# A change to a kernel

A Trainium2 kernel in raw Bass. Each change is traced through the code before it is run; then its result is given, and at the end why.

## The inputs

From the reference program:

~~~python
D_MODEL = 1024
BATCH = 1
SEQ = 512
DEPTH = 2
DEC_BATCH = 8
DEC_SEQ = 1
PAST_LEN = 4096
PAGE_SIZE = 128
D_MIX = D_MODEL
N_MIXERS = 4
W_GROUP = D_MIX // N_MIXERS
N_HEADS = 4
HEAD_DIM = W_GROUP // N_HEADS
GDN_CONV = 4
SC_CONV = 3
GLA_RANK = 16
GLA_NORMALIZER = 16.0
CHUNK = 64
D_FF = 2816
N_EXPERTS = 8
TOP_K = 2
D_FF_EXPERT = 1408
N_DENSE = (DEPTH + 1) // 2
N_MOE = DEPTH // 2
EPS = 1e-6
N_STATE = 7
SPLIT_SIZES = (
    [W_GROUP] * 4 + [N_HEADS] * 2 +
    [W_GROUP] * 4 + [N_HEADS] * 2 +
    [W_GROUP] * 3 +
    [W_GROUP] * 4 + [GLA_RANK]
)
D_IN = sum(SPLIT_SIZES)
kernel_name = 'hybrid_mlstm_gdn_conv_gla_step'
~~~

The reference program's inputs, by name, type and shape:

~~~text
x_prompt: float32 [1, 512, 1024]
x_sample: float32 [8, 1, 1024]
state_mlstm_C: float32 [2, 8, 4, 64, 64]
state_mlstm_n: float32 [2, 8, 4, 64]
state_mlstm_m: float32 [2, 8, 4]
state_gdn_S: float32 [2, 8, 4, 64, 64]
state_gdn_conv: float32 [2, 8, 3, 768]
state_sc_conv: float32 [2, 8, 2, 256]
state_gla_S: float32 [2, 8, 4, 64, 64]
w_in: float32 [2, 1024, 3872]
g_mix: float32 [2, 1024]
mlstm_b_i: float32 [2, 4]
mlstm_b_f: float32 [2, 4]
mlstm_norm: float32 [2, 256]
gdn_conv_w: float32 [2, 768, 4]
gdn_a_log: float32 [2, 4]
gdn_dt_bias: float32 [2, 4]
gdn_norm: float32 [2, 256]
sc_conv_w: float32 [2, 256, 3]
gla_w_gate: float32 [2, 16, 256]
gla_b_gate: float32 [2, 256]
gla_norm: float32 [2, 256]
w_out: float32 [2, 1024, 1024]
g_ffn: float32 [2, 1024]
ffn_w_gate: float32 [1, 1024, 2816]
ffn_w_up: float32 [1, 1024, 2816]
ffn_w_down: float32 [1, 2816, 1024]
moe_w_router: float32 [1, 1024, 8]
moe_b_router: float32 [1, 8]
moe_w_gate: float32 [1, 8, 1024, 1408]
moe_w_up: float32 [1, 8, 1024, 1408]
moe_w_down: float32 [1, 8, 1408, 1024]
g_final: float32 [1024]
~~~

## The kernel

This version passes the check below. Parts that the changes do not touch are left out, as marked.

~~~python
from contextlib import ExitStack
import numpy as np
import concourse.bass as bass
from concourse import mybir
F32 = mybir.dt.float32
F32R = mybir.dt.float32r
ALU = mybir.AluOpType
ACT = mybir.ActivationFunctionType
AX = mybir.AxisListType
P = 128
D = 1024
KT = D // P
T, NB = 512, 8
TOK = T + NB
HALF = TOK // 2
LAYERS = 2
HEADS, DH = 4, 64
# ... lines 18 to 22 left out
GEXP, GF = 10, 11
# ... lines 24 to 31 left out
ZU, OU = 31, 8
OK1, OQ = 6, 4
OW = OU + OU // OQ
# ... lines 35 to 37 left out
RAW, SPLIT = 3, 2
RAW_E, SPLIT_E = 6, 3
UNITS = [ZU + OW + 2 * EU, ZU + OW + EXPERTS * EU]
KCH, KSC = 4, 3
CW = T + KCH - 1 + NB * KCH + 1
# ... lines 43 to 55 left out
for _name, _w in (("ident", 128), ("neg", 128), ("tri", 128), ("lvl", 896), ("bones", 128), ("ones", 256),
# ... lines 57 to 61 left out
def constants():
# ... lines 63 to 70 left out
    put("lvl", np.stack(lv, 1).astype(np.float32))
    put("bones", (s // DH == t // DH).astype(np.float32))
    put("ones", np.broadcast_to(np.arange(2 * P) // DH != 2, (P, 2 * P)).astype(np.float32))
# ... lines 74 to 86 left out
    put("one", np.ones((P, 1), np.float32))
# ... lines 88 to 99 left out
def build(nc, A, O):
    with ExitStack() as ctx:
        def sb(name, shape, dt=F32, stack=ctx):
            return stack.enter_context(nc.sbuf_tensor("sb_" + name, shape, dt))
        X = sb("x", [P, KT, TOK])
        normed = ExitStack()
        Hhi, Hlo = sb("h_hi", [P, KT, TOK], F32R, normed), sb("h_lo", [P, KT, TOK], F32R, normed)
        normed.close()
        more = ExitStack()
        Whi3, Wlo3 = sb("w_hi3", [P, GF * P], F32R, more), sb("w_lo3", [P, GF * P], F32R, more)
        Wraw3 = sb("w_raw3", [P, RAW_E - RAW, GF * P], stack=more)
        SGG, AFG = sb("sgg", [P, 2, CAP], stack=more), sb("afg", [P, 2, CAP], stack=more)
        rest = sb("rest", [P, 2 * KT * TOK - (RAW_E - RAW + 2) * GF * P - 4 * CAP], stack=more)
        ctx.enter_context(more)
        Wraw = sb("w_raw", [P, RAW, GF * P])
        Whi, Wlo = sb("w_hi", [P, SPLIT, GF * P], F32R), sb("w_lo", [P, SPLIT, GF * P], F32R)
        con = sb("con", [P, CONW])
        par = sb("par", [P, PARW])
        mixers = ExitStack()
        Y = sb("y", [P, KT, TOK], stack=mixers)
        GA = sb("ga", [P, 6 * CW + 2 * TOK], stack=mixers)
        GB = sb("gb", [P, 8, TOK], stack=mixers)
        S = sb("s", [P, 14522], stack=mixers)
        mixers.close()
        ffn = ExitStack()
# ... lines 125 to 136 stand in the diff
        HG, AG = sb("hg", [P, KT, 2, CAP], F32R, experts), sb("ag", [P, GF, 2, CAP], F32R, experts)
        yt = sb("yt", [P, KT * CAP], stack=experts)
        YT = yt[:, :].rearrange("p (k t) -> p k t", k=KT)
        SelG = sb("sel_g", [P, NT, CAP], F32R, experts)
        HROW = sb("h_row", [P, 2, D], stack=experts)
        KEY, KC = sb("key", [P, NT, 8], stack=experts), sb("key_col", [P, NT], stack=experts)
        GH, GE = sb("gate_parts", [P, NT, 8, 2], F32R, experts), sb("gate_e", [P, NT, 4], F32R, experts)
        GC, GCN = sb("gate_col", [P, 2], stack=experts), sb("gate_next", [P, 2], stack=experts)
        IDX = sb("slot_token", [P, 2], mybir.dt.uint32, experts)
        ADR = sb("token_slot", [P, NT, 2], mybir.dt.uint32, experts)
        NI, BEAT = sb("turns", [1, 1], mybir.dt.int32, experts), sb("beat", [1, 1], stack=experts)
        RWG = sb("router_w", [P, KT, EXPERTS], stack=experts)
        RST, SS = sb("rs_tok", [P, NT], stack=experts), sb("ss_tok", [P, NT], stack=experts)
        RC = sb("router_c", [P, 4, NT], stack=experts)
# ... lines 151 to 156 left out
        experts.close()
# ... lines 158 to 160 left out
        YCD = nc.dram_tensor("rows_c", (LAYERS, P, 2 * TOK), F32, kind="Internal").ap()
        PS = ctx.enter_context(nc.psum_tensor("ps", [P, 8, 512], F32))
        sem = {}
# ... lines 164 to 166 left out
        new("a_ord", "af_v", "ahi_a", "at_v", "beta_p", "conv_v", "ct_g", "da_a", "dec_v", "down_v", "dx_p",
# ... lines 168 to 175 left out
            "selg_v", "sglu_v", "silu_a", "silu_g", "so_a", "so_g", "sq2_a", "sq_a",
            "ssilu_a", "ssq_p", "st_v", "stail_a", "state_d", "stored", "stored_g", "sums_v", "tail_a", "tq_a",
            "tq_p", "tr_p", "turns_v", "unit_done", "up_p", "uw_p", "uw_v", "v_ord", "vn_v", "vp_a", "w_hi", "w_lo",
            "wo_add", "xm_a", "xt0_v", "xtr_p", "xtu_v", "xu_v", "y_p", "ys_a", "yt_v", "z_evac", "z_p", "zero_g", "zt_p")
        new(*[f"w_raw{i}" for i in range(RAW_E)])
        new("load_x0", "load_x1", "ssum_v", "xtk_p", "xtk_v", "htk_a", "idx_v", "hrow_d", "yrow_a", "ys_d",
            "beat_g", "final_v", "final_a", "y_stored", "r1_d", "r2_d", "slot_v")
        count = dict.fromkeys(sem, 0)
        def inc(ins, name):
            ins.then_inc(sem[name], 1)
            count[name] += 1
            return ins
# ... lines 188 to 197 left out
        ident, ones, bones, tri, neg = cn("ident"), cn("ones"), cn("bones"), cn("tri"), cn("neg")
        lvl = cn("lvl").rearrange("p (l t) -> p l t", l=7)
        ones, onesh = ones[:, 0:P], [ones[:, DH + DH * h:DH + DH * h + P] for h in range(2)]
# ... lines 201 to 208 left out
        def cut(o, *shape):
            n = int(np.prod(shape))
            v = S[:, o:o + n]
# ... lines 212 to 234 left out
        CB = GA[:, 0:6 * CW].rearrange("p (j w) -> p j w", j=6)
        GZ = GA[:, 6 * CW:].rearrange("p (j w) -> p j w", j=2)
# ... lines 237 to 268 left out
            return ap.rearrange("p (a b) -> p a b", a=2)
        SQ4 = [cut(R0 + o, TOK) for o in (0, TOK, 5 * TOK, 6 * TOK)]
        SQ8 = [cut(R0 + TOK * k, TOK) for k in range(KT)]
# ... lines 272 to 282 stand in the diff
            if u < ZU + OW:
                return OK1 if ZU <= u < ZU + OU else KT
            return KT if (u - ZU - OW) % EU < 2 * GF else GF
        UB = [0, UNITS[0]]
        E0 = UB[1] + ZU + OW
# ... lines 288 to 292 left out
            return it * (EU // RAW_E) + (i // RAW_E + ((E0 + j) // RAW + 1 if j < RAW else 1))
        def split_e(i):
# ... lines 295 to 305 stand in the diff
        OO = [("o", i) for i in range(OU)]
        END = [("o2", 0)] + [(s, m) for m in range(1, OU) for s in ("sq", "o2")] + [("sq", OU), "rnf"]
# ... lines 308 to 335 left out
        def _(sp):
# ... lines 337 to 342 left out
            for l in range(LAYERS):
                for i in range(ZU):
                    load(UB[l] + i, (KT, (UB[l] + i) % RAW), A["wz"][l, ZSEQ[i]])
                for i in range(OU):
                    u = UB[l] + ZU + i
                    load(u, (OK1, u % RAW), A["wo"][l, i, :, 0:OK1 * P])
                for i in range(OU // OQ):
                    u = UB[l] + ZU + OU + i
                    sp.wait_ge(sem["w_lo"], u - RAW + 1)
                    sp.dma_start(Wraw[:, u % RAW, 0:KT * P].rearrange("p (m n) -> p m n", m=OQ),
                                 A["wo"][l, OQ * i:OQ * i + OQ, :, OK1 * P:KT * P].rearrange("m p n -> p m n")).then_inc(sem[f"w_raw{u % RAW}"], 16)
                base = UB[l] + ZU + OW
# ... lines 355 to 365 left out
                else:
                    def load_e(it, i, src):
                        if isinstance(it, int) and i < RAW_E:
                            if i < RAW:
                                sp.wait_ge(sem["w_lo"], E0 + i - RAW + 1)
                            elif i == RAW:
                                sp.wait_ge(sem["unit_done"], E0)
# ... lines 373 to 395 left out
        def _(pool):
            for a, b in (CON["ones"], (CON["eps"][0], CON["one"][1])):
# ... lines 398 to 419 left out
                pool.wait_ge(sem["stored"], stored[0])
                inc(pool.memset(SMZ, 0.0), "so_g")
# ... lines 422 to 428 stand in the diff
                        pool.dma_start(flat[c], S[:, 1024:1024 + EXPERTS * ROUNDS * CAP * D // (16 * P)]).then_inc(sem["ys_d"], 16)
                    pool.wait_ge(sem["ys_d"], ZD)
                    pool.wait_ge(sem["down_v"], KT * DENSE)
                pool.dma_start(par[:, :], A["par"][l]).then_inc(sem["load_par"], 16)
                if l == 0:
# ... lines 434 to 436 left out
                    for a, b in ((0, CON["ones"][0]), (CON["ones"][1], CON["eps"][0]), (CON["one"][1], CONW)):
                        pool.dma_start(con[:, a:b], A["con"][:, a:b]).then_inc(sem["load_con"], 16)
                inc(pool.memset(S[:, R0 + 4160:R0 + 5720], 0.0), "zero_g")
                inc(pool.memset(CB[:, :, 0:KCH - 1], 0.0), "zero_g")
                inc(pool.memset(CB[:, :, CW - 1:CW], 0.0), "zero_g")
                for j in range(6):
                    pool.dma_start(CB[:, j, T + KCH - 1:CW - 1].rearrange("p (b w) -> p b w", w=KCH)[:, :, 0:KCH - 1],
# ... lines 444 to 455 left out
                inc(pool.memset(S[:, 2176:4608], 0.0), "zero_g")
# ... lines 457 to 463 left out
                inc(pool.memset(S[:, 0:2176], 0.0), "zero_g")
# ... lines 465 to 497 left out
            def step(before):
                pool.wait_ge(sem["beat_g"], before + 1)
                pool.tensor_tensor(BEAT[0:1, :], cn("one", slice(0, 1)), cn("one", slice(0, 1)), ALU.mult).then_inc(sem["beat_g"], 1)
# ... lines 501 to 531 left out
        def _(pe):
            def mm(out, lhsT, rhs, start=True, stop=True):
                return pe.matmul(out, lhsT, rhs, start=start, stop=stop, skip_group_check=True)
            def first_two(g, banks, fresh):
                split = [split_place(g + u, KT) for u in range(2)]
                for k in range(KT):
                    pe.wait_ge(sem["h_lo"], fresh + k + 1)
                    for (whi, wlo), bank in zip(split, banks):
                        for h in range(2):
                            out, t = bank[:, h, :], slice(h * HALF, (h + 1) * HALF)
                            w = slice(k * P, (k + 1) * P)
                            mm(out, whi[:, w], Hhi[:, k, t], k == 0, False)
                            mm(out, whi[:, w], Hlo[:, k, t], False, False)
                            last = mm(out, wlo[:, w], Hhi[:, k, t], False, k == KT - 1)
                        if k == KT - 1:
                            inc(last, "unit_done")
            def unit(g, banks, k, hi, lo, last_tile=None, fresh=None, tiles=None):
                whi, wlo = split_place(g, k)
                for i in range(k):
                    j = tiles[i] if tiles else i
                    if last_tile is not None and j == k - 1:
                        pe.wait_ge(sem["glu_v"], last_tile)
                    if fresh is not None:
                        pe.wait_ge(sem["h_lo"], fresh + i + 1)
                    for h in range(2):
                        out, t = banks[:, h, :], slice(h * HALF, (h + 1) * HALF)
                        w = slice(j * P, (j + 1) * P)
                        mm(out, whi[:, w], hi[:, j, t], i == 0, False)
                        mm(out, whi[:, w], lo[:, j, t], False, False)
                        last = mm(out, wlo[:, w], hi[:, j, t], False, i == k - 1)
                return last
# ... lines 563 to 569 stand in the diff
                    if p == 0:
                        pe.wait_ge(sem["w_lo"], g + 2)
# ... lines 572 to 578 stand in the diff
                if m == 1:
                    W(pe, "dec_v", l, 3)
                if m >= 2:
                    W(pe, "wo_add", l, m - 1)
                g = UB[l] + ZU + m
                pe.wait_ge(sem["w_lo"], g + 1)
                inc(unit(g, slot(m % 2), OK1, Hhi, Hlo, fresh=None if m else l * 24 + 8, tiles=OTILES), "unit_done")
            def o2(l, m):
                W(pe, "wo_add", l, OU + m - 1)
                g = UB[l] + ZU + OU + m // OQ
                s, banks = g % SPLIT, slot(m % 2)
                pe.wait_ge(sem["w_lo"], g + 1)
                for i in range(KT - OK1):
                    if m == 0:
                        pe.wait_ge(sem["h_lo"], l * 24 + 8 + OK1 + i + 1)
                    a = ((m % OQ) * (KT - OK1) + i) * P
                    for h in range(2):
                        out, t = banks[:, h, :], slice(h * HALF, (h + 1) * HALF)
                        mm(out, Whi[:, s, a:a + P], Hhi[:, OK1 + i, t], i == 0, False)
                        mm(out, Whi[:, s, a:a + P], Hlo[:, OK1 + i, t], False, False)
                        last = mm(out, Wlo[:, s, a:a + P], Hhi[:, OK1 + i, t], False, i == KT - OK1 - 1)
                inc(last, "unit_done" if m % OQ == OQ - 1 else "od_p")
            def ssq(n):
                if n == 0:
                    for j in range(KT // 2):
                        pe.wait_ge(sem["ssum_v"], j + 1)
                        for h in range(2):
                            last = mm(PS[:, 4 + h, 0:HALF], ones, square(0, 2 * j)[:, h * HALF:(h + 1) * HALF],
# ... lines 607 to 615 stand in the diff
                if m:
                    pe.wait_ge(sem["xtk_v"], m)
                for i in range(NT):
                    last = pe.transpose(PS[0:TT, 4 + i // 4, (i % 4) * P:(i % 4) * P + P], X[:, m, i * TT:(i + 1) * TT], ident)
                inc(last, "xtk_p")
                if m == 0:
                    pe.wait_ge(sem["slot_v"], 1)
                for h in range(2):
                    last = mm(PS[0:8, 6 + h, 0:HALF], RWG[:, m, :], X[:, m, h * HALF:(h + 1) * HALF], m == 0, m == KT - 1)
# ... lines 625 to 631 stand in the diff
            def tq(l):
                W(pe, "rows_v", l)
                W(pe, "rex_a", l)
# ... lines 635 to 638 left out
            def pair_bc(lo, hi_, rows, at, name):
                for hp in range(2):
                    for h in range(2):
                        last = mm(M[2 * hp + h][:, 0:HALF], ehp[lo:hi_, hp, :], rows[lo:hi_, h * HALF:(h + 1) * HALF])
                inc(last, name)
            def head_sums(src, name):
                for j in range(2):
                    for h in range(2):
                        last = mm(M[2 * j + h][:, 0:HALF], bones, src[:, j, h * HALF:(h + 1) * HALF])
# ... lines 648 to 664 left out
            def glog(l, head):
# ... lines 666 to 668 left out
                elif head == 2:
# ... lines 670 to 872 left out
            for l in range(LAYERS):
# ... lines 874 to 902 left out
                def group(e, first):
# ... lines 904 to 917 left out
                    for m in range(KT):
# ... lines 919 to 923 left out
                        inc(unit(e * EU + base + 2 * GF + m, slot(DOWN_SLOT[m]), GF, Ahi, Alo,
                                 e * GF + GF if m == 0 else None), "unit_done")
# ... lines 926 to 928 left out
            base = UB[1] + ZU + OW
            def narrow(i, bank, k, parts, last_tile=None):
                whi, wlo = split_e(i)
                for j in range(k):
# ... lines 933 to 935 left out
                    mm(PS[:, bank, 0:2 * CAP], whi[:, w], parts[:, j, :, :].rearrange("p w n -> p (w n)"), j == 0, False)
                    last = mm(PS[:, bank, 0:CAP], wlo[:, w], parts[:, j, 0, :], False, j == k - 1)
                return last
            def key(it):
                pe.wait_ge(sem["selg_v"], it + 1)
                for s in range(2):
                    for i in range(NT):
                        last = mm(PS[0:ST_, 6, 4 * s:4 * s + 4], SelG[0:TT, i, s * ST_:(s + 1) * ST_], GE[0:TT, i, :],
                                  i == 0, i == NT - 1)
                inc(last, "key_p")
            def turned(it):
                pe.wait_ge(sem["hrow_d"], it * 32 + 32)
                for k in range(KT):
                    for s in range(2):
                        a = (k % 3) * CAP + s * ST_
                        last = pe.transpose(PS[:, k // 3, a:a + ST_], HROW[0:ST_, s, k * P:(k + 1) * P], ident[0:ST_, 0:ST_])
                    if k in (2, 5, 7):
                        inc(last, "hg_p")
            def rows_out(it):
                pe.wait_ge(sem["yt_v"], it * KT + KT)
                pe.wait_ge(sem["gc_v"], it + 2)
                for s in range(2):
                    for m in range(KT):
                        last = pe.transpose(PS[0:ST_, (6 if s == 0 else 4) + m // 4, (m % 4) * P:(m % 4) * P + P],
                                            YT[:, m, s * ST_:(s + 1) * ST_], ident)
                    inc(last, "tr_p")
            def turn(it, before=None):
                for f in range(GF):
# ... lines 964 to 968 left out
                    for j in range(2):
                        i = 2 * f + j
                        pe.wait_ge(sem["w_lo"], it * EU + (base + i + 1))
                        inc(narrow(i, 2 * j + f % 2, KT, HG), "unit_done")
# ... lines 973 to 978 left out
                for m in range(KT):
# ... lines 980 to 985 left out
                    elif m >= 2:
                        pe.wait_ge(sem["yt_v"], it * KT + (m - 1))
                    inc(narrow(2 * GF + m, 4 + m % 2, GF, AG, it * GF + GF if m == 0 else None), "unit_done")
# ... lines 989 to 996 left out
            for i in range(NT):
# ... lines 998 to 1000 left out
                elif i == 4:
                    pe.wait_ge(sem["final_v"], 4 * NT + 1)
                    pe.wait_ge(sem["final_a"], NT + 3)
                for k in range(KT):
                    last = mm(PS[:, 2 * (i % 4) + k // 4, (k % 4) * TT:(k % 4 + 1) * TT], XTK[0:TT, i, k * P:(k + 1) * P],
# ... lines 1006 to 1008 left out
        def _(act):
            def split_at(g):
# ... lines 1011 to 1023 stand in the diff
                u = ZSEQ[p]
                if p == 0:
                    table("sigmoid_and_others")
# ... lines 1027 to 1033 stand in the diff
                    W(act, "zero_g", l, 3)
                    act.wait_ge(sem["load_par"], 16 * (l + 1))
                    act.activation(halves(ri), ps[0:4], ACT.Identity, bias=pr("gate_b", slice(0, 4)))
                    act.activation(halves(rf), ps[32:36], ACT.Identity, bias=pr("gate_b", slice(32, 36)))
# ... lines 1038 to 1043 stand in the diff
                    act.activation(CB[:, j, 3 + HALF:3 + T], ps[:, 1, 0:T - HALF], ACT.Copy)
                    ex(CB[:, j, T + KCH - 1:CW - 1].rearrange("p (b w) -> p b w", w=KCH)[:, :, KCH - 1],
                       ps[:, 1, T - HALF:HALF], ACT.Copy, "z_evac")
                elif u < 9:
                    ex(halves(GZ[:, u - 7, :]), ps, ACT.Copy, "z_evac")
                elif u < 17:
                    if u == 9:
                        W(act, "sc_v", l)
                    elif u == 13:
                        W(act, "zero_g", l, 5)
                    ex(halves(GB[:, u - 9, :]), ps, ACT.Copy, "z_evac", scale=DH ** -0.5 if u in (11, 12) else 1.0)
                elif u < 25:
                    if u == 17:
                        W(act, "dec_v", l, 1)
                    elif u == 23:
                        W(act, "hn_v", l, 3)
                    ex(halves(LA[:, u - 17, :]), ps, ACT.Copy, "z_evac", scale=DH ** -0.5 if u < 19 else 1.0)
                else:
# ... lines 1062 to 1064 left out
                    ex(halves(GB[:, u - 25, :]), ps, ACT.Copy, "z_evac")
            def sq(l, n, k):
                if n == 0:
                    act.wait_ge(sem[f"load_x{2 * k // KT}"], 8 * KT)
                elif n % 2:
                    W(act, "wo_add", l, OU + k + 1)
                else:
                    act.wait_ge(sem["down_v"], KT * (DENSE - 1) + k + 1)
                if n and k >= 4:
                    act.wait_ge(sem["ssum_v"], sums_before(n) + max(k - 4, 1))
                ex(square(n, k), X[:, k, :], ACT.Square, "sq_a")
            def rn(l, n):
# ... lines 1077 to 1084 stand in the diff
                ex(RS, RS, ACT.Exp, "rs_a", scale=-0.5)
                for k in range(KT):
                    act.wait_ge(sem["h_f"], n * KT + k + 1)
                    if k == 0:
                        act.wait_ge(sem["unit_done"], UB[l] + (0 if n % 2 == 0 else ZU + OW))
                    ex(Hhi[:, k, :], TH[:, k % 2, :], ACT.Copy, "h_hi")
# ... lines 1091 to 1114 left out
            def gtail(l):
# ... lines 1116 to 1118 left out
                for j in range(6):
                    last = act.activation(TAIL[:, j, 3:27].rearrange("p (b w) -> p b w", w=3),
                                          CB[:, j, T + KCH - 1:CW - 1].rearrange("p (b w) -> p b w", w=KCH)[:, :, 1:4],
                                          ACT.Copy)
                inc(last, "tail_a")
            def silu(l, part):
                js = slice(4, 6) if part else slice(0, 4)
                table("silu_and_others")
                W(act, "conv_v", l, 24 if part else 16)
                own(act, "tail_a")
                ex(CB[:, js, 0:T], CY[:, js, 0:T], ACT.Silu, "silu_a")
                ex(CB[:, js, T:TOK], CY[:, js, T + KCH - 1:CV:KCH], ACT.Silu, "silu_a")
# ... lines 1131 to 1143 stand in the diff
                ex(ls[i].rearrange("p (a b) -> p a b", a=4), PS[:, 4:8, 0:HALF], ACT.Ln, "ln2_a", bias=EPSC)
                if i:
                    own(act, "ln2_a")
# ... lines 1147 to 1167 left out
            def qe(l):
                W(act, "qe_p", l)
                ex(EGB.rearrange("p j w -> p (j w)").rearrange("p (a b) -> p a b", a=4), PS[:, 4:8, 0:HALF],
# ... lines 1171 to 1192 left out
                    ex(OL[:, :, T:TOK], SM[:, 6, :].rearrange("p (h b) -> p h b", h=2), ACT.Copy, "o_a")
            def hna(l, i):
                o_, sq = ((OG, SQG), None, (OL, SQL))[i]
# ... lines 1196 to 1202 stand in the diff
                name = "hsq_a" if i == 1 else "a_ord"
                ex(sf.rearrange("p (a b) -> p a b", a=4), PS[:, 4:8, 0:HALF], ACT.Ln, name, scale=1.0 / DH,
                   bias=0.0 if i == 1 else EPSC)
                own(act, name)
                ex(sf, sf, ACT.Exp, "hrs_a", scale=-0.5)
            def gate(l, i):
                own(act, "z_evac")
                if i == 1:
# ... lines 1211 to 1216 stand in the diff
                    W(act, "mbc_p", l, i + 1)
                    ex(dst.rearrange("p j w -> p (j w)").rearrange("p (a b) -> p a b", a=4), PS[:, 4:8, 0:HALF],
                       ACT.Copy, "mbc_a")
# ... lines 1220 to 1238 left out
            def mout(l):
                W(act, "out_p", l, 4)
                ex(DA[:, :, 0:T], PS[:, 6:8, :], ACT.Abs, "da_a")
                ex(OM[:, :, 0:T], PS[:, 4:6, :], ACT.Copy, "da_a")
# ... lines 1243 to 1252 left out
            def lga(l):
                W(act, "lg_p", l)
                W(act, "dec_v", l, 2)
                for hp in range(2):
                    a = PAR["gla_b"][0] + hp
                    ex(halves(GG[:, hp, :]), PS[:, 4 + 2 * hp:6 + 2 * hp, 0:HALF], ACT.Identity, "lsp_a", bias=par[:, a:a + 1])
# ... lines 1259 to 1299 left out
            def yhi(l, part):
                if part == 0:
                    act.wait_ge(sem["unit_done"], UB[l] + ZU)
                elif part == 1:
                    act.wait_ge(sem["state_d"], l * 80 + 80)
                else:
                    W(act, "hn_v", l, 6 if part == 2 else 9)
                for k in OTILES[2 * part:2 * part + 2]:
# ... lines 1308 to 1316 stand in the diff
                act.wait_ge(sem["ssq_p"], 2 * LAYERS)
                ex(RST[0:TT, :], PS[0:TT, 0, 0:NT], ACT.Ln, scale=1.0 / D, bias=EPSC[0:TT, :])
# ... lines 1319 to 1323 left out
                for i in range(NT):
                    ex(HTK[0:TT, i, :], XTK[0:TT, i, :], ACT.Copy, "htk_a", scale=RST[0:TT, i:i + 1])
# ... lines 1326 to 1331 stand in the diff
                         lga=lga, lgb=lgb, lk=lk, ltok=ltok, lst=lst, lsub=lsub, yhi=yhi)
            for l in range(LAYERS):
                for step in ORDER_A:
# ... lines 1335 to 1337 left out
                    elif name == "rnm":
                        rn(l, 2 * l)
                    elif name == "rnf" and l == 0:
                        rn(l, 2 * l + 1)
                    elif name == "gout":
                        outs(l, 0, OG)
                    elif name == "lout":
                        outs(l, 2, OL)
                    elif name in STEPS:
# ... lines 1347 to 1349 left out
                base = ZU + OW
                act.wait_ge(sem["stored_g"], 1)
                def group(e, last):
                    def split_next(i):
                        split_at(base + e * EU + i + 2)
                    for f in range(GF):
                        if e or f:
                            split_next(2 * f)
                        act.wait_ge(sem["unit_done"], e * EU + (base + 2 * f + 1))
                        ex(halves(SG[:, f % 2, :]), slot(1 - f % 2), ACT.Silu, "silu_g")
# ... lines 1360 to 1370 stand in the diff
            base = UB[1] + ZU + OW
            def split_turn(it, i):
# ... lines 1373 to 1376 left out
                act.wait_ge(sem["unit_done"], it * EU + (base + i - SPLIT_E + 1))
                inc(act.activation(split_e(i)[0][:, 0:n], raw[:, 0:n], ACT.Copy), "w_hi")
            def turned(it):
                for k in range(KT):
                    act.wait_ge(sem["hg_p"], it * 3 + (k // 3 + 1))
                    g = PAR["g_ffn"][0] + k
                    ex(HG[:, k, 0, :], PS[:, k // 3, (k % 3) * CAP:(k % 3 + 1) * CAP], ACT.Copy, "hgh_a", scale=par[:, g:g + 1])
            def rows_out(it):
                act.wait_ge(sem["ys_d"], it * 32 + HXD)
                act.wait_ge(sem["slot_v"], it + 2)
                for s in range(2):
                    act.wait_ge(sem["tr_p"], it * 2 + (s + 1))
                    b = 6 if s == 0 else 4
                    ex(YROW[0:ST_, s, :].rearrange("p (a b) -> p a b", a=2), PS[0:ST_, b:b + 2, :], ACT.Copy, "yrow_a",
# ... lines 1391 to 1407 left out
            split_turn(0, -1)
            turned(0)
# ... lines 1410 to 1415 stand in the diff
                inc(act.activation(R2[0:TT, i, :], XTK[0:TT, i, :], ACT.Square), "final_a")
            act.wait_ge(sem["final_v"], 3 * NT)
# ... lines 1418 to 1420 left out
            for i in range(NT):
                act.wait_ge(sem["xtk_p"], KT + i + 1)
                for k in range(4, KT):
                    a = PAR["g_final"][0] + k
                    last = act.activation(YO[:, k, i * TT:(i + 1) * TT], PS[:, 2 * (i % 4) + 1, (k % 4) * TT:(k % 4 + 1) * TT],
# ... lines 1426 to 1428 left out
        def _(dve):
            def split_at(g):
                l = int(g >= UB[1])
                k = kind_of(g - UB[l])
                hi, lo = split_place(g, k)
                dve.wait_ge(sem["w_hi"], g + 1)
                inc(dve.tensor_tensor(lo, Wraw[:, g % RAW, 0:k * P], hi.bitcast(F32), ALU.subtract), "w_lo")
# ... lines 1436 to 1447 left out
            def z(l, p):
                if p:
# ... lines 1450 to 1457 stand in the diff
                else:
                    W(dve, "od_p", l, m + 1 - m // OQ)
                W(dve, "wo_add", l, m + 1)
                tt(halves(X[:, m, :]), slot(m % 2), halves(X[:, m, :]), ALU.add, "wo_add")
                if l and m == 0:
# ... lines 1463 to 1470 stand in the diff
                    dve.wait_ge(sem["stored_g"], LAYERS)
                cp(XTK[0:TT, 0:4, m * P:(m + 1) * P], PS[0:TT, 4, :].rearrange("p (i d) -> p i d", i=4))
                cp(XTK[0:TT, 4, m * P:(m + 1) * P], PS[0:TT, 5, 0:P], "xtk_v")
            def sq(n, k):
                total = square_sum(n)
# ... lines 1476 to 1482 stand in the diff
                    tt(total, square(n, 0) if k == 1 else total, square(n, k), ALU.add, "ssum_v")
            def rn(l, n):
# ... lines 1485 to 1492 stand in the diff
                def low(k):
                    dve.wait_ge(sem["h_hi"], l * 24 + (0 if n % 2 == 0 else 16) + k + 1)
                    tt(Hlo[:, k, :], TH[:, k % 2, :], Hhi[:, k, :].bitcast(F32), ALU.subtract, "h_lo")
# ... lines 1496 to 1878 left out
            def router():
# ... lines 1880 to 1887 left out
                dve.wait_ge(sem["rs_a"], 2 * LAYERS)
# ... lines 1889 to 1957 left out
            for l in range(LAYERS):
                for step in ORDER_V:
# ... lines 1960 to 1964 left out
                    elif name == "rnm":
                        rn(l, 2 * l)
                    elif name == "sq":
                        sq(2 * l + 1, arg - 1)
                    elif name == "rnf":
                        if l:
                            tokens(OU - 1)
                        else:
                            rn(l, 2 * l + 1)
                    elif name in STEPS:
# ... lines 1975 to 1977 left out
                base = ZU + OW
                dve.wait_ge(sem["stored_g"], 1)
                def group(e, last):
                    def split_next(i):
                        split_at(base + e * EU + i + 2)
                    for f in range(GF):
                        if e or f:
                            split_next(2 * f)
                        dve.wait_ge(sem["unit_done"], e * EU + (base + 2 * f + 2))
                        dve.wait_ge(sem["silu_g"], e * GF + (f + 1))
                        af = AF[:, f % 2, :]
                        tt(halves(af), slot(2 + f % 2), halves(SG[:, f % 2, :]), ALU.mult, "af_v")
                        split_next(2 * f + 1)
# ... lines 1991 to 1996 stand in the diff
                            sq(2, m - 1)
                        if not last or m < KT - 1:
                            split_next(2 * GF + m)
# ... lines 2000 to 2002 left out
            base = UB[1] + ZU + OW
            def split_turn(it, i):
                i += 2
                n = (GF if 2 * GF <= i % EU else KT) * P
                hi, lo = split_e(i)
                dve.wait_ge(sem["w_hi"], it * EU + (base + i + 1))
                inc(dve.tensor_tensor(lo[:, 0:n], raw_e(i)[1][:, 0:n], hi[:, 0:n].bitcast(F32), ALU.subtract), "w_lo")
# ... lines 2010 to 2022 left out
            def slots(it):
                dve.wait_ge(sem["key_p"], it + 1)
                k = PS[0:ST_, 6, 0:8].rearrange("p (s w) -> p s w", s=2)
                cp(IDX[0:ST_, :], k[:, :, 2], "idx_v")
                inc(dve.tensor_reduce(GCN[0:ST_, :], k[:, :, 0:2], AX.X, ALU.add), "gc_v")
            def turned(it):
                for k in range(KT):
# ... lines 2030 to 2032 left out
                    stt(HG[:, k, 1, :], PS[:, k // 3, (k % 3) * CAP:(k % 3 + 1) * CAP], par[:, g:g + 1],
                        HG[:, k, 0, :].bitcast(F32), ALU.mult, ALU.subtract, "hgl_v")
            def both(out, bank, name):
                inc(dve.tensor_reduce(out, PS[:, bank, 0:2 * CAP].rearrange("p (w n) -> p n w", w=2), AX.X, ALU.add), name)
            def turn(it, before=None):
                e = it if isinstance(it, int) else it % EXPERTS
                e1 = it + 1 if isinstance(it, int) else (it + 1) % EXPERTS
                for f in range(GF):
                    af, sg = AFG[:, f % 2, :], SGG[:, f % 2, :]
                    dve.wait_ge(sem["unit_done"], it * EU + (base + 2 * f + 1))
                    both(sg, f % 2, "sums_v")
                    split_turn(it, 2 * f)
                    dve.wait_ge(sem["unit_done"], it * EU + (base + 2 * f + 2))
# ... lines 2046 to 2062 left out
                for m in range(KT):
                    if m == 2:
                        turned(it + 1)
                    dve.wait_ge(sem["unit_done"], it * EU + (base + 2 * GF + m + 1))
# ... lines 2067 to 2199 left out
~~~

## The check

Each version is built for the chip and then run in the instruction-level simulator with its race detector on. The run must end, and the outputs must be finite and agree with the reference within bounds. A version can fail by a data race, a semaphore race, a deadlock, NaN or inf, wrong values, a read of memory that it has not written, or a refusal by the build. The simulator fills memory that was never written with NaN and refuses most reads of bytes that still belong to an earlier tile. The race detector takes semaphore waits and drains, with what follows from them, as order. Queue order serves between TensorE's matmuls and transposes, except in the row-tile case below; on another engine it does not order a compute instruction's write after an earlier compute instruction's read, whatever the distance. It also counts as data races, when nothing orders them, two engines on one PSUM bank and 32-partition quadrant, reads included; two matmuls from different row tiles of one tiling mode into one bank and quadrant; and two Pool instructions in which different Q7 cores both read or both write the same 16 partitions, the cores being counted from each operand's start partition. A wait on an engine's compute instruction covers its earlier compute instructions. Most reads of SBUF or PSUM bytes last written under another tensor's name are refused, padding included.

## Change 1, to the kernel above

~~~diff
--- before.py
+++ after.py
@@ -125,12 +125,11 @@
         Ahi, Alo = sb("a_hi", [P, GF, TOK], F32R, ffn), sb("a_lo", [P, GF, TOK], F32R, ffn)
         SG = sb("silu_g", [P, 2, TOK], stack=ffn)
         AF = sb("act_f", [P, 2, TOK], stack=ffn)
-        THIRD = [None, (sb("third_hi", [P, KT * P], F32R, ffn), sb("third_lo", [P, KT * P], F32R, ffn))]
         ffn.close()
-        early = ExitStack()
-        sb("early_pad", [P, 4 * TOK], stack=early)
-        THIRD[0] = sb("early_hi", [P, KT * P], F32R, early), sb("early_lo", [P, KT * P], F32R, early)
-        early.close()
+        first = ExitStack()
+        sb("first_pad", [P, 16 * TOK + 6 * CW + 2 * TOK + 3584], stack=first)
+        FIRST = [(sb(f"first_hi{i}", [P, KT * P], F32R, first), sb(f"first_lo{i}", [P, KT * P], F32R, first)) for i in range(2)]
+        first.close()
         experts = ExitStack()
         XTK, R1, R2 = (sb(n, [P, NT, D], stack=experts) for n in ("x_tok", "rows_1", "rows_2"))
         HTK = R1
@@ -272,11 +271,13 @@
         def square(n, k):
             return SQ4[k % 4] if n else SQ8[k]
         def sums_before(n):
-            return KT // 2 + (n - 1) * (KT - 1) if n else 0
+            return KT // 2 + (n - 1) * (KT - 2) if n else 0
         def square_sum(n):
             return RS
         def slot(i):
             return PS[:, 2 * i:2 * i + 2, 0:HALF]
+        def z_slot(p):
+            return slot(3 if p == 2 else p % 2)
         M = [PS[:, 4 + i, :] for i in range(4)]
         DOWN_SLOT = [0, 3, 1, 2, 1, 2, 0, 3]
         def kind_of(u):
@@ -295,11 +296,10 @@
             j = i % SPLIT_E
             return (Whi[:, (E0 + j) % SPLIT, :], Wlo[:, (E0 + j) % SPLIT, :]) if j < SPLIT else (Whi3, Wlo3)
         LAST = sum(UNITS)
-        THIRD_OF = {UB[0] + 2: 0, UB[0] + ZU + OW + 2: 1, UB[1] + 2: 0}
-        AHEAD = [(UB[0], UB[0] + 1, UB[0] + 2), (UB[0] + ZU + OW + 1, UB[0] + ZU + OW + 2), (UB[1] + 1, UB[1] + 2), ()]
+        FIRST_OF = {b + i: i for b in (UB[0], UB[0] + ZU + OW, UB[1]) for i in range(2)}
         def split_place(g, k):
-            if g in THIRD_OF:
-                hi, lo = THIRD[THIRD_OF[g]]
+            if g in FIRST_OF:
+                hi, lo = FIRST[FIRST_OF[g]]
                 return hi[:, 0:k * P], lo[:, 0:k * P]
             return Whi[:, g % SPLIT, 0:k * P], Wlo[:, g % SPLIT, 0:k * P]
         Z = [("z", i) for i in range(ZU)]
@@ -422,7 +422,7 @@
             for l in range(LAYERS):
                 if l:
                     pool.wait_ge(sem["unit_done"], UB[0] + ZU + OW + 3)
-                    inc(pool.memset(S[:, 1024:4608], 0.0), "beat_g")
+                    inc(pool.memset(S[:, 1024:3584], 0.0), "beat_g")
                     own(pool, "beat_g")
                     flat = YSD.rearrange("(c a) p d -> c (a p d)", c=16).rearrange("c (q w) -> c q w", q=P)
                     for c in range(16):
@@ -563,7 +563,7 @@
             def z(l, p):
                 if p == 0 and l:
                     pe.wait_ge(sem["down_v"], KT * DENSE)
-                if p >= 2:
+                if p > 2:
                     W(pe, "z_evac", l, p - 1)
                 g = UB[l] + p
                 if p < 2:
@@ -572,7 +572,7 @@
                         first_two(g, (slot(0), slot(1)), l * 24)
                     return
                 pe.wait_ge(sem["w_lo"], g + 1)
-                inc(unit(g, slot(p % 2), KT, Hhi, Hlo), "unit_done")
+                inc(unit(g, z_slot(p), KT, Hhi, Hlo), "unit_done")
             def o(l, m):
                 if m == 0:
                     W(pe, "z_evac", l)
@@ -607,9 +607,12 @@
                                       j == 0, j == KT // 2 - 1)
                     inc(last, "ssq_p")
                     return
-                pe.wait_ge(sem["ssum_v"], sums_before(n + 1))
+                pe.wait_ge(sem["ssum_v"], sums_before(n) + KT - 2)
                 for h in range(2):
-                    last = mm(PS[:, 4 + h, 0:HALF], ones, square_sum(n)[:, h * HALF:(h + 1) * HALF])
+                    mm(PS[:, 4 + h, 0:HALF], ones, square_sum(n)[:, h * HALF:(h + 1) * HALF], True, False)
+                pe.wait_ge(sem["sq_a"], n * KT + KT)
+                for h in range(2):
+                    last = mm(PS[:, 4 + h, 0:HALF], ones, square(n, KT - 1)[:, h * HALF:(h + 1) * HALF], False, True)
                 inc(last, "ssq_p")
             def tokens(m):
                 W(pe, "wo_add", 1, OU + m + 1)
@@ -625,7 +628,7 @@
                 if m == KT - 1:
                     inc(last, "rt_p")
             def ssq_tokens():
-                pe.wait_ge(sem["ssum_v"], sums_before(4))
+                pe.wait_ge(sem["ssum_v"], sums_before(2 * LAYERS - 1) + KT - 1)
                 for i in range(NT):
                     last = mm(PS[0:TT, 0, i:i + 1], square_sum(3)[:, i * TT:(i + 1) * TT], ones[:, 0:1])
                 inc(last, "ssq_p")
@@ -1011,13 +1014,12 @@
                 l = int(g >= UB[1])
                 k = kind_of(g - UB[l])
                 act.wait_ge(sem[f"w_raw{g % RAW}"], 16 * (g // RAW + 1))
-                if g == UB[1] + 2:
-                    act.wait_ge(sem["unit_done"], UB[1])
-                elif g >= SPLIT and g not in THIRD_OF:
+                if g >= SPLIT and g not in FIRST_OF:
                     act.wait_ge(sem["unit_done"], g - SPLIT + 1)
                 inc(act.activation(split_place(g, k)[0], Wraw[:, g % RAW, 0:k * P], ACT.Copy), "w_hi")
             def table(name):
                 act.preload_act_table_set(name)
+            LOGEXP = "natural_log_exp_and_others"
             def ex(out, in_, func, name="a_ord", **kw):
                 return inc(act.activation(out, in_, func, **kw), name)
             def z(l, p):
@@ -1027,7 +1029,7 @@
                 else:
                     split_at(UB[l] + p + 2)
                 act.wait_ge(sem["unit_done"], UB[l] + p + 1)
-                ps = slot(p % 2)
+                ps = z_slot(p)
                 if u == 0:
                     if l:
                         act.wait_ge(sem["down_v"], KT * DENSE)
@@ -1038,6 +1040,7 @@
                     act.activation(halves(ra), ps[64:68], ACT.Identity, bias=pr("gate_b", slice(64, 68)))
                     act.activation(halves(rb), ps[96:100], ACT.Sigmoid)
                     ex(halves(RA[96:128, :]), ps[0:32], ACT.Copy, "z_evac")
+                    table(LOGEXP)
                 elif u < 7:
                     j = u - 1
                     act.activation(CB[:, j, 3:3 + HALF], ps[:, 0, :], ACT.Copy)
@@ -1077,8 +1080,9 @@
                 if n % 2 == 0:
                     for k in range(KT - 1 if l else 0, KT):
                         sq(l, n, k)
-                for g in AHEAD[n]:
-                    split_at(g)
+                if n == 0:
+                    for g in range(3):
+                        split_at(g)
                 act.wait_ge(sem["ssq_p"], n + 1)
                 ex(halves(RS), PS[:, 4:6, 0:HALF], ACT.Ln, scale=1.0 / D, bias=EPSC)
                 own(act, "a_ord")
@@ -1131,13 +1135,12 @@
                 if part:
                     own(act, "z_evac")
                     ex(GZ, GZ, ACT.Silu, "silu_a")
-                    table("exp_and_others")
+                table(LOGEXP)
             def l2q(l):
                 own(act, "silu_a")
                 W(act, "rows_v", l)
                 for i in range(2):
                     ex(LS[i], CB[:, 2 * i:2 * i + 2, 0:TOK], ACT.Square, "sq2_a")
-                table("natural_log")
             def l2(l, i):
                 ls = [x.rearrange("p j w -> p (j w)") for x in LS]
                 W(act, "l2_p", l, i + 1)
@@ -1196,7 +1199,6 @@
                 W(act, "dec_v", l, i + 1)
                 own(act, "o_a")
                 ex(sq, o_, ACT.Square, "hsq_a")
-                table("natural_log")
             def hnb(l, i):
                 sf = (SQG, DA, SQL)[i].rearrange("p j w -> p (j w)")
                 W(act, "hn_p", l, i + 1)
@@ -1211,6 +1213,7 @@
                     ex(GB[:, 6:8, :], GB[:, 6:8, :], ACT.Sigmoid, "gate_a")
                 else:
                     ex(LA[:, 6:8, :], LA[:, 6:8, :], ACT.Silu, "gate_a")
+                table(LOGEXP)
             def mbc(l):
                 W(act, "hn_v", l, 3)
                 for i, dst in enumerate((WI, EMN)):
@@ -1308,9 +1311,14 @@
                     ex(Hhi[:, k, :], YCL[:, k - 4, :] if part == 1 else Y[:, k, :], ACT.Copy, "h_hi")
             def o(l, m):
                 split_at(UB[l] + ZU + m + 2)
+                if l == 0 and m == OU - 1:
+                    split_at(ZU + OW)
+                    split_at(ZU + OW + 1)
             def o2(l, m):
-                if m % OQ == OQ - 1 and (l or m < OU - 1):
+                if l and m % OQ == OQ - 1:
                     split_at(UB[l] + ZU + OU + m // OQ + 2)
+                elif m == OQ - 1:
+                    split_at(ZU + OW + 2)
             def router():
                 act.wait_ge(sem["rt_p"], 1)
                 ex(halves(LGT), PS[0:8, 6:8, 0:HALF], ACT.Copy, "rexp_a")
@@ -1326,6 +1334,7 @@
                     if i == 2:
                         act.wait_ge(sem["sel_v"], 1)
                         ex(RTK[:, 4, :, :], RTK[:, 4, :, :], ACT.Exp, "rexp_a")
+            table(LOGEXP)
             act.wait_ge(sem["load_con"], 32)
             STEPS = dict(z=z, o=o, o2=o2, rows=rows, rex=rex, tq=tq, gtail=gtail, silu=silu, l2q=l2q, l2=l2, gate=gate, glog=glog,
                          inv=inv, qe=qe, gst=gst, hna=hna, hnb=hnb, mbc=mbc, mtok=mtok, mst=mst, mlog=mlog, mout=mout, md=md,
@@ -1360,11 +1369,14 @@
                         split_next(2 * f + 1)
                         act.wait_ge(sem["af_v"], e * GF + (f + 1))
                         ex(Ahi[:, f, :], AF[:, f % 2, :], ACT.Copy, "ahi_a")
+                    if last:
+                        table(LOGEXP)
                     for m in range(KT):
                         if last and m:
                             sq(1, 2, m - 1)
-                        if not last or m < KT - 1:
-                            split_next(2 * GF + m)
+                        split_next(2 * GF + m)
+                        if last and m == KT - 1:
+                            split_at(UB[1] + 2)
                 for e in range(DENSE):
                     group(e, e == DENSE - 1)
             router()
@@ -1410,6 +1422,7 @@
             turn(0)
             with act.Fori(0, final) as before:
                 turn(before + 1, before)
+            table(LOGEXP)
             rows_out(final)
             for i in range(NT):
                 act.wait_ge(sem["final_v"], NT + i + 1)
@@ -1450,8 +1463,12 @@
                     split_at(UB[l] + p + 2)
             def o(l, m):
                 split_at(UB[l] + ZU + m + 2)
+                if l == 0 and m == OU - 1:
+                    split_at(ZU + OW)
                 dve.wait_ge(sem["unit_done"], UB[l] + ZU + m + 1)
                 tt(halves(X[:, m, :]), slot(m % 2), halves(X[:, m, :]), ALU.add, "wo_add")
+                if l == 0 and m == OU - 1:
+                    split_at(ZU + OW + 1)
             def o2(l, m):
                 if m % OQ == OQ - 1:
                     dve.wait_ge(sem["unit_done"], UB[l] + ZU + OU + m // OQ + 1)
@@ -1463,8 +1480,10 @@
                     a = PAR["g_ffn"][0]
                     tt(RWG[:, :, :], pr("router").rearrange("p (k e) -> p k e", k=KT),
                        par[:, a:a + KT].rearrange("p (k o) -> p k o", o=1).broadcast_to([P, KT, EXPERTS]), ALU.mult, "slot_v")
-                if m % OQ == OQ - 1 and (l or m < OU - 1):
+                if l and m % OQ == OQ - 1:
                     split_at(UB[l] + ZU + OU + m // OQ + 2)
+                elif m == OQ - 1:
+                    split_at(ZU + OW + 2)
             def tokens(m):
                 dve.wait_ge(sem["xtk_p"], m + 1)
                 if m == 0:
@@ -1476,7 +1495,7 @@
                 if n == 0 and k % 2:
                     dve.wait_ge(sem["sq_a"], k + 1)
                     tt(square(0, k - 1), square(0, k - 1), square(0, k), ALU.add, "ssum_v")
-                elif n and k:
+                elif n and 0 < k < KT - (n < 3):
                     dve.wait_ge(sem["sq_a"], n * KT + k + 1)
                     if k > 1:
                         dve.wait_ge(sem["ssum_v"], sums_before(n) + k - 1)
@@ -1485,8 +1504,9 @@
                 if n % 2 == 0:
                     for k in range(KT - 1 if l else 0, KT):
                         sq(n, k)
-                for g in AHEAD[n]:
-                    split_at(g)
+                if n == 0:
+                    for g in range(3):
+                        split_at(g)
                 dve.wait_ge(sem["rs_a"], n + 1)
                 dve.wait_ge(sem["load_par"], 16 * min(l + 1, LAYERS))
                 col = ("g_mix", "g_ffn")[n % 2]
@@ -1991,6 +2011,9 @@
                         dve.wait_ge(sem["ahi_a"], e * GF + (f + 1))
                         tt(Alo[:, f, :], af, Ahi[:, f, :].bitcast(F32), ALU.subtract, "glu_v")
                     for m in range(KT):
+                        if last and m == KT - 1:
+                            split_next(2 * GF + m)
+                            split_at(UB[1] + 2)
                         dve.wait_ge(sem["unit_done"], e * EU + (base + 2 * GF + m + 1))
                         tt(halves(X[:, m, :]), slot(DOWN_SLOT[m]), halves(X[:, m, :]), ALU.add, "down_v")
                         if last and m:
~~~

### Trace

1. The hunks in order.
 - Allocation: `THIRD` and `early` go; `first` holds a pad and `FIRST`, two hi/lo pairs of 1024 words.
 - `sums_before` steps by KT-2 rather than KT-1; `z_slot` puts p=2 in slot 3 (banks 6, 7).
 - `FIRST_OF` replaces `THIRD_OF` and `AHEAD`; `split_place` follows it.
 - Pool: zero memset of S shrinks to 1024:3584.
 - PE z: `z_evac` is waited for only when p > 2; output goes to `z_slot(p)`.
 - PE ssq: two accumulated pairs of matmuls, waits on `ssum_v` and `sq_a`; `ssq_tokens` gets a new count.
 - ACT `split_at`: the condition on `unit_done` changes, and the UB[1]+2 special case goes.
 - ACT tables: `LOGEXP` preloads are added, and the preloads of `exp_and_others` and `natural_log` go. ACT z reads `z_slot(p)`.
 - ACT and DVE `rn`, `o`, `o2` and the last dense group: where units are split moves. DVE `sq` stops one tile earlier for n < 3.

2. Place of `FIRST`. The pad is 16·520 + 6·CW + 1040 + 3584 words, with CW = 512+3+32+1 = 548, so 8320+3288+1040+3584 = 16232. Mixers hold Y (4160), GA (4328) and GB (4160), 12648 words, before S. `FIRST` is therefore S words 3584 to 7680. The printed ffn tensors end at 26·520 = 13520, below 16232. The end, 20328, lies within the mixers' 27170 words, so space is no issue.

3. Does the smaller memset still cover the source of the zeroing DMA? The source is `S[:, 1024:1024 + EXPERTS*ROUNDS*CAP*D // (16*P)]`, which is 4·ROUNDS·CAP words with 8 experts. It fits 2560 words if ROUNDS·CAP ≤ 640. ROUNDS and CAP stand in left-out lines, so this stays open.

4. Unit numbers. OW = 8 + 8//4 = 10 and ZU = 31, so layer 0's FFN begins at unit 41. `2 * GF` up units and KT down units make EU = 30 by the indexing `2 * GF + m`; UB[1] = 41 + 60 = 101. `FIRST_OF` holds 0, 1, 41, 42, 101, 102. Units 2, 43 and 103 are not in it, and use `Whi[:, g % SPLIT]`.

5. PSUM for z. p=0 and p=1 use banks 0-3, p=2 banks 6-7. p=3 waits for two evacuations and reuses slot 1, whose reader is p=1; p=4 waits for three and reuses slot 0, whose reader is p=0. At layer 1, `DOWN_SLOT[7]` = 3 means banks 6-7 were read by the last `down_v` add, and `pe.wait_ge(sem["down_v"], KT * DENSE)` at p=0 closes that. Whether a mixer step may write banks 6-7 before ACT evacuates p=2 depends on the left-out orders.

6. ssq counts for n = 1: additions run for k = 1..6, six increments, and `sums_before(1) + KT - 2` = 4+6 = 10. `sums_before(2)` = 4+6 = 10 agrees. For n = 3, k = 1..7 gives seven, and `sums_before(3) + KT - 1` = 16+7 = 23 matches. The last square is added by the PE after `sq_a` reaches n·8+8. The first matmul of each bank starts and the second accumulates, in banks 4 and 5 separately; nothing intervenes there on the PE queue.

7. ACT `rn(0, 0)`. After the squares it runs
 `for g in range(3): split_at(g)`, and then `act.wait_ge(sem["ssq_p"], n + 1)`, Ln, Exp and the loop that writes `Hhi`.
 `split_at(0)` and `split_at(1)`: g < SPLIT, so only `w_raw` is waited for. `split_at(2)`: the line is `if g >= SPLIT and g not in FIRST_OF:` with SPLIT = 2. 2 >= 2 holds, and 2 is absent from the dictionary. So ACT executes `act.wait_ge(sem["unit_done"], 2 - 2 + 1)`, which is `unit_done` ≥ 1.

8. Can `unit_done` reach 1 without ACT going on? The first unit is produced by PE `z(0, 0)`, which waits `w_lo` ≥ 2 (met by splits 0 and 1) and then calls `first_two(0, ..., 0)`. There `pe.wait_ge(sem["h_lo"], fresh + k + 1)` with fresh = 0 and k = 0 needs `h_lo` ≥ 1. `inc(last, "unit_done")` comes only at k = 7, needing `h_lo` ≥ 8. `h_lo` is raised by DVE `low(k)`, after `dve.wait_ge(sem["h_hi"], l * 24 + ... + k + 1)`. `h_hi` comes from ACT's `ex(Hhi[:, k, :], ...)` later in the same `rn(0, 0)`, behind the blocked wait; the Trainium skill's PSUM page states that the ScalarE queue is strict FIFO. DVE is itself held in `split_at(2)` at `w_hi` ≥ 3, which also comes from the blocked ACT. The ring is ACT to PE to DVE to ACT.

9. Did the removed code avoid this? The old `THIRD_OF` named UB[0]+2, so g = 2 skipped the wait and had its own buffer. The new code gives own buffers to units 0 and 1 instead, leaving `Whi[:, 0]` free for unit 2, but the count g - SPLIT + 1 still treats unit 0 as its earlier user. No printed line lowers it, and the whole of `split_at` is visible.

10. The same condition recurs. `split_at(ZU + OW + 2)` in ACT `o2(0, 3)` is g = 43 and waits for `unit_done` ≥ 42, that is unit 41, which belongs to the FFN whose `Hhi` ACT writes later in `rn(0, 1)`. `split_at(UB[1] + 2)` in the last group is g = 103 and waits for 102, that is unit 101 of the next layer. Both would block too, but they come after step 7's.

11. Other places. The act-table loads only select a set. The write of `FIRST` at units 41 and 42 into S during `o(0, 7)` waits, through `split_at(40)`, for `unit_done` ≥ 39; whether other engines still use S 3584:7680 is not visible.

12. Ranking. The wait in step 7 lies on the first pass of the first norm and is reached on every schedule, before any projection runs. The open matters in steps 3, 5 and 11 arise later. The forecast is a deadlock: ACT would wait for unit 0 to finish while unit 0 waits for ACT's `Hhi`.

Verdict before the run: it deadlocks (chance of passing: 3 in 100).

### Result

The version deadlocked.

~~~text
DeadlockException: Deadlock detected!
simulate(): machine quiescent with 44 timeline(s) still parked — deadlock:
  core 0 I-11875: parked on SemWait { wait: SyncWait { sync_type: semaphore, id: 211, ant_name: Some("unit_done"), wait_mode: sem_ge_imm, wait_value: Some(1), wait_reg: None }, receive_overhead_ns: 8 }
  core 0 I-1274: parked on SemWait { wait: SyncWait { sync_type: semaphore, id: 126, ant_name: Some("h_lo"), wait_mode: sem_ge_imm, wait_value: Some(1), wait_reg: None }, receive_overhead_ns: 29 }
[cut]
~~~

## Trying a fix

Steps 7, 8 and 10 found it: `unit_done` parked at 1 is ACT in `split_at(2)`, `h_lo` at 1 is PE; the rest is cut. The wait must name the `Whi` slot's real last user: none for 2, units 39 and 99 for 43 and 103.

~~~diff
--- before.py
+++ after.py
@@ -1015,6 +1015,7 @@
                 k = kind_of(g - UB[l])
                 act.wait_ge(sem[f"w_raw{g % RAW}"], 16 * (g // RAW + 1))
-                if g >= SPLIT and g not in FIRST_OF:
-                    act.wait_ge(sem["unit_done"], g - SPLIT + 1)
+                used = g - SPLIT * (2 if g - SPLIT in FIRST_OF else 1)
+                if used >= 0 and g not in FIRST_OF:
+                    act.wait_ge(sem["unit_done"], used + 1)
                 inc(act.activation(split_place(g, k)[0], Wraw[:, g % RAW, 0:k * P], ACT.Copy), "w_hi")
             def table(name):
~~~

Units 2 and 3 no longer wait. Units 43 and 103 wait for 40 and 100, which PE reaches in `o2(0, 3)` and the last group's tile 6 without those splits. Units 44 and 104 wait for 41 and 101, so each `Whi` slot stays guarded. The remaining risk is a fault hidden so far: `FIRST` shares S words 3584 to 7680 with mixer data and a Pool memset of 2176:4608 whose waits are left out. A pass is more likely than not. Chance of passing: 82 in 100.

The patched version passed the check.

The pass confirms that the cycle is gone, for the simulator only, since the patched version was not run on a chip. The patch cures the fault and gives up no part of the change. It also drops the wait at unit 3 and lowers those at 44 and 104 from 43 and 103 to 41 and 101, which was not tested alone. The memory doubt in the forecast rested on left-out waits.

## Why change 1 failed

The rule comes from the code: a wait in ACT's queue cannot be met by work that needs a later ACT instruction. A wait before a write to a shared `Whi` place need only cover that place's last user. In the earlier passing kernel unit 2 was in `THIRD_OF`, with its own buffer and no `unit_done` wait. A chip would hang too: the code's waits form the cycle.

The trace in hindsight. The forecast was right, with the right cause; step 7 decided it and step 8 closed the ring. Step 1 is false in "stops one tile earlier for n < 3": the branch is `elif n and 0 < k < KT - (n < 3)`, so it holds for n = 1 and 2 only. Step 10's further blocks at g = 43 and g = 103 follow from the code but were not run by themselves; the patched version has neither. Steps 3, 5 and 11 left doubts on left-out lines: the size of the zeroing source, later writers of banks 6-7, and users of S 3584 to 7680. The patched version keeps those lines, so its pass closes them for the simulator.

To carry over. When private buffers move from one set of work units to another, recompute for each unit which earlier unit last used its shared place; a fixed `g - SPLIT + 1` can then name a unit that needs the waiting engine's own later work.
